# A change to a kernel

A Trainium2 kernel in raw Bass. Each change is traced through the code before it is run; then its result is given, and at the end why.

## The inputs

From the reference program:

~~~python
D_MODEL = 1024
BATCH = 1
SEQ = 512
DEPTH = 2
N_A = DEPTH // 2
N_B = DEPTH - N_A
HEAD_DIM = 64
MEM_LEN = 256
N_MEM_HEADS = 4
MEM_WIDTH = N_MEM_HEADS * HEAD_DIM
MIX_WIDTH = D_MODEL - MEM_WIDTH
CONV_CH = MIX_WIDTH
CONV_WIDTH = 31
N_FOX_HEADS = MIX_WIDTH // HEAD_DIM
D_FF = 2816
FFN_CONV_WIDTH = 3
BLOCK_Q = 128
RMS_EPS = 1e-6
LN_EPS = 1e-5
ROPE_THETA = 10000.0
N_SB_HEADS = D_MODEL // (2 * HEAD_DIM)
N_DSA_HEADS = D_MODEL // (2 * HEAD_DIM)
N_IDX_HEADS = 4
IDX_DIM = 64
DSA_TOPK_MAX = 256
N_DIFF_HEADS = D_MODEL // (2 * HEAD_DIM)
DIFF_DIM = HEAD_DIM
D_FF_2 = ((-(-8 * D_MODEL // 3)) + 255) // 256 * 256
SB_W = N_SB_HEADS * HEAD_DIM
DSA_W = N_DSA_HEADS * HEAD_DIM
EVEN_SPLITS = (SB_W, SB_W, SB_W, DSA_W, HEAD_DIM, HEAD_DIM, N_IDX_HEADS * IDX_DIM, IDX_DIM, N_IDX_HEADS)
EVEN_IN = sum(EVEN_SPLITS)
EVEN_OUT = SB_W + DSA_W
DIFF_W = N_DIFF_HEADS * 2 * DIFF_DIM
N_EVEN = (DEPTH + 1) // 2
N_ODD = DEPTH // 2
ALPHA = (2 * DEPTH) ** 0.25
def setup_inputs(seed=0):
    out = dict(first_inputs(seed))
    for name, value in second_inputs(seed + 1).items():
        if name != "x":
            out[name + "_2"] = value
    return out
def setup_inputs(seed=0):
    import zlib
    import numpy as np
    out = dict(_drawn_inputs(seed))
    spreads = {}
    factors = {'b_glu': 3.468,
     'ln_b': 3.742,
     'g_kv': 2.741,
     'g_mem': 8.0,
     'b_mod_2': 4.014,
     'lam_q1_2': 6.522,
     'lam_k1_2': 5.073,
     'lam_q2_2': 4.9,
     'lam_k2_2': 8.0,
     'subln_g_2': 22.841,
     'b_dw_f': 3.641}
    for name, (base, spread) in spreads.items():
        noise = np.random.default_rng([zlib.crc32(name.encode()), seed]).standard_normal(out[name].shape)
        drawn = base * np.exp(spread * noise) if base else spread * noise
        out[name] = jnp.asarray(drawn.astype(out[name].dtype))
    for name, factor in factors.items():
        out[name] = (out[name] * factor).astype(out[name].dtype)
    return out
~~~

## The kernel

This version passes the check below. Parts that the changes do not touch are left out, as marked.

~~~python
import itertools
import math
from contextlib import ExitStack
import concourse.bass as bass
from concourse import mybir
F32 = mybir.dt.float32
F32R = mybir.dt.float32r
B16 = mybir.dt.bfloat16
I32 = mybir.dt.int32
ACT = mybir.ActivationFunctionType
ALU = mybir.AluOpType
AX = mybir.AxisListType
P = 128
# ... lines 14 to 16 left out
QT = SEQ // P
MEM = 256
DH = 64
# ... lines 20 to 27 left out
OUT_BANK = 7
# ... lines 29 to 43 left out
MOD_STRIP = 1024
MOD_PARTS = 12
# ... lines 46 to 50 left out
def build(nc, a, out):
    ctx = ExitStack()
    with ctx:
        def sb(name, shape, dt=F32, where=ctx):
# ... lines 55 to 65 left out
        before = sb("before", [P, P])
# ... lines 67 to 81 left out
        probsT = sb("probsT", [P, 2, 2, SEQ])
        small = sb("small", [P, 128])
        eps_rms, eps_ln = small[:, 0:1], small[:, 1:2]
        neg_lam, gate_bias = small[:, 2:3], small[:, 3:4]
# ... lines 86 to 90 left out
        neg_max, row_sum, row_inv = small[:, 16:32], small[:, 32:48], small[:, 48:64]
# ... lines 92 to 113 left out
        row_of, rows = {}, 0
# ... lines 115 to 119 left out
        with ExitStack() as side:
            hH = sb("hH", [P, KD, SEQ], F32R, side)
            hL = sb("hL", [P, KD, SEQ], F32R, side)
# ... lines 123 to 140 left out
        with ExitStack() as main:
            gH = sb("gH", [P, KD, SEQ], F32R, main)
            gL = sb("gL", [P, KD, SEQ], F32R, main)
# ... lines 144 to 160 left out
            gate = sb("gate", [P, SEQ], F32, main)
# ... lines 162 to 171 left out
            chosen = sb("chosen", [P, QT, SEQ], F32, main)
# ... lines 173 to 179 left out
        ps = ctx.enter_context(nc.psum_tensor("ps", [P, 8, SEQ], F32))
# ... lines 181 to 187 left out
        def at(t, k, lo=0, hi=SEQ):
# ... lines 189 to 193 left out
            def __init__(self, name, engine):
                self.sem = ctx.enter_context(nc.semaphore(name))
                self.count = START
                self.engine = engine
                Signal.made.append(self)
# ... lines 199 to 219 left out
        scaled, normed, gate_ready = Signal("scaled", "dve"), Signal("normed", "dve"), Signal("gate_ready", "dve")
        heads_taken, rows_in = Signal("heads_taken", "act"), Signal("rows_in", "pe")
        summed, sums_in, turned_heads = Signal("summed", "pe"), Signal("sums_in", "pe"), Signal("turned_heads", "pe")
        logits_in, turned_in, value_in = Signal("logits_in", "pe"), Signal("turned_in", "pe"), Signal("value_in", "pe")
# ... lines 224 to 232 left out
        squares, roots, highs = Signal("squares", "act"), Signal("roots", "act"), Signal("highs", "act")
        swapped, gates = Signal("swapped", "act"), Signal("gates", "act")
        ff_pre, ff_silu, ff_high = Signal("ff_pre", "act"), Signal("ff_silu", "act"), Signal("ff_high", "act")
        staged, exp_in, turned_act = Signal("staged", "act"), Signal("exp_in", "act"), Signal("turned_act", "act")
# ... lines 237 to 241 left out
        parts, lows = Signal("parts", "dve"), Signal("lows", "dve")
# ... lines 243 to 262 left out
            def __init__(self, form, kt, pieces, width, tokens, gain):
                self.n, self.slot, self.part = len(Strip.made), len(Strip.made) % 2, len(Strip.made) % SLOTS
                Strip.made.append(self)
                self.form, self.kt, self.pieces, self.width, self.tokens, self.gain = form, kt, pieces, width, tokens, gain
                Strip.landed[self.slot] += 16 * len(pieces)
                self.all_landed = Strip.landed[self.slot]
                wide = -(-tokens // (2 * P)) if form == "B" else -(-width // P)
                self.tiles = [Tile(self, f) for f in range(wide)]
                self.size = kt * width
# ... lines 272 to 279 left out
            def __init__(self, strip, f):
                self.strip, self.f = strip, f
                self.bank = next(Tile.ring)
                self.slot = len(Tile.made) % 4
                Tile.made.append(self)
                self.done = tile_done.reserve(1) + 1
                self.free = bank_read[self.bank].reserve(1)
                self.read = self.free + 1
# ... lines 288 to 327 left out
            def __init__(self, form, count, kt, pieces, take, width=STRIP, tokens=SEQ, gain=None, order=None):
                self.form, self.kt, self.take = form, kt, take
                self.strips = [Strip(form, kt, pieces(s), width, tokens, gain(s) if gain else None) for s in range(count)]
                for s, st in enumerate(self.strips):
                    st.run, st.s = self, s
                loads.extend(self.strips)
                self.prepare, self.order, self.errands = None, order, no_errands
                take.attach(self)
# ... lines 336 to 413 left out
        def columns(w, lo, n, k0=0, kt=KD):
            return span(w.rearrange("(k p) c -> p k c", p=P)[:, k0:k0 + kt, :], lo, n)
        def plain(w, lo=0, k0=0, kt=KD):
# ... lines 417 to 420 left out
            def __init__(self, signal_high, signal_low, tiles, first=0):
                self.signal_high, self.signal_low, self.first, self.tiles = signal_high, signal_low, first, tiles
                self.high0, self.low0 = signal_high.reserve(tiles), signal_low.reserve(tiles)
# ... lines 424 to 460 left out
            def __init__(self, dst, scale=1.0):
                self.dst, self.scale = dst, scale
# ... lines 463 to 471 left out
            def __init__(self, dst, n=SEQ, first=0, scale=1.0):
                self.dst, self.n, self.first, self.scale = dst, n, first, scale
# ... lines 474 to 478 left out
            def __init__(self, dst, scale=lambda s: 1.0):
                self.dst, self.scale = dst, scale
# ... lines 481 to 484 left out
        class TakeValues(Take):
            def __init__(self, dst):
                self.dst = dst
# ... lines 488 to 491 left out
            def scalar_tile(self, act, tile):
                if tile.f == 0:
                    to, values = self.halves(tile)
                    act.wait_ge(tile_done.sem, tile.done)
                    act.activation(to, values, ACT.Copy).then_inc(bank_read[tile.bank].sem, 1)
            def vector_tile(self, dve, tile):
                if tile.f == 1:
                    to, values = self.halves(tile)
# ... lines 500 to 502 left out
            def __init__(self, dst, root):
                self.dst, self.root = dst, root
# ... lines 505 to 514 left out
            def __init__(self, layer):
                self.layer = layer
# ... lines 517 to 523 left out
            def __init__(self, dst, scale=lambda f: 1.0):
                self.dst, self.scale = dst, scale
# ... lines 526 to 576 left out
        class TakeResidual(Take):
            def __init__(self, gain=None, then=None, norm=None, aside=None, step0=0):
                self.gain, self.then, self.norm, self.aside, self.step0 = gain, then, norm, aside, step0
# ... lines 580 to 602 left out
            def vector_take(self, dve, s, st):
# ... lines 604 to 615 left out
                first, second = st.tiles
# ... lines 617 to 636 left out
                if self.then == "split":
                    for tile in st.tiles:
                        k = 2 * s + tile.f
                        x, mine = xT[:, k, :], hH[:, k, :].bitcast(F32)
# ... lines 641 to 646 left out
        class TakeGlu(Take):
# ... lines 648 to 650 left out
            def scalar_take(self, act, s, st):
                value, gate_in = st.tiles
# ... lines 653 to 656 left out
            def vector_take(self, dve, s, st):
                value, gate_in = st.tiles
# ... lines 659 to 687 left out
        class TakeFF(Take):
            def __init__(self, first, conv=None):
                self.first, self.conv = first, conv
# ... lines 691 to 769 left out
            def vector_plain(self, dve):
                for s, st in self.numbered():
                    gate_in, value = st.tiles
# ... lines 773 to 780 left out
            def __init__(self, first=0, tiles=KD):
                self.first, self.tiles = first, tiles
                self.gate = Gate(highs, lows, tiles, first)
# ... lines 784 to 795 left out
        def spread_quarters(pe, bank, src, row=0):
# ... lines 797 to 809 left out
            def __init__(self, take, columns=False):
                self.take, self.gate, self.columns = take, take.gate, columns
                self.summed0, self.root0 = summed.reserve(2 if columns else 1), roots.reserve(2 if columns else 1)
                self.inverted0 = inverted.reserve(1)
# ... lines 814 to 834 left out
        class NormParts(Parts):
# ... lines 836 to 871 left out
            def scalar(self, act):
# ... lines 873 to 880 left out
                for k in range(KD):
# ... lines 882 to 888 left out
                    else:
                        act.activation(xT[:, k, :], xT[:, k, :], ACT.Identity, bias=col(self.bname, self.k0 + k)
                                       ).then_inc(highs.sem, 1)
# ... lines 892 to 900 left out
            def low(self, dve, k):
                if self.modulated:
                    dve.wait_ge(plains.sem, self.plain0 + k + 1)
                    dve.tensor_tensor(hL[:, k, :], tmpA[:, k % 4, :], hH[:, k, :].bitcast(F32), ALU.subtract).then_inc(lows.sem, 1)
            def vector(self, dve):
                if self.bname:
# ... lines 907 to 918 left out
                    dve.reciprocal(quarter_std, quarter_var).then_inc(inverted.sem, 1)
                    dve.wait_ge(spread_out.sem, self.spread0 + 1)
                    self.centre(dve, 0)
                else:
                    dve.wait_ge(roots.sem, self.root0 + 1)
                    dve.reciprocal(quarter_inv, quarter_std).then_inc(inverted.sem, 1)
# ... lines 925 to 937 left out
        class Stage:
            apart = True
            def __init__(self):
                stages.append(self)
# ... lines 942 to 948 left out
            def __init__(self, prepare, *made, source=None, apart=False):
                super().__init__()
                self.prepare, self.runs, self.apart = prepare, made, apart
                self.sourceH, self.sourceL = source or (hH, hL)
                if isinstance(prepare, LateRoot):
                    made[0].prepare = prepare
# ... lines 955 to 966 left out
        class FeedForward(Stage):
            apart = False
# ... lines 969 to 1002 left out
            def __init__(self, q, k, values, out, ready, keys=SEQ, masked=True, row=None, blend=False, folded=False):
                self.folded = folded
                self.q, self.k, self.values, self.out, self.ready = q, k, values, out, ready
                self.keys, self.masked, self.row, self.blend = keys, masked, row, blend
                self.heads = 1 if blend else 2
        class PairGate:
            def __init__(self, pairs):
                self.order = [p.out for p in pairs]
                self.high0, self.low0 = highs.reserve(len(pairs)), lows.reserve(len(pairs))
            def high(self, pe, k):
                if k in self.order:
                    pe.wait_ge(highs.sem, self.high0 + self.order.index(k) + 1)
            def low(self, pe, k):
                if k in self.order:
                    pe.wait_ge(lows.sem, self.low0 + self.order.index(k) + 1)
        class Gates(Parts):
            def __init__(self, *gates):
                self.gates, self.gate = gates, self
            def high(self, pe, k):
                for g in self.gates:
                    g.high(pe, k)
            def low(self, pe, k):
# ... lines 1025 to 1037 stand in the diff
                self.gate = PairGate(pairs) if norm is None else norm.attach(pairs)
                self.taken0 = heads_taken.reserve(len(pairs)) if norm else 0
                self.before = [(bank_read[b], bank_read[b].count) for first in sets for b in (first, first + 1) if b < RING]
                self.plan(pace)
            def plan(self, pace):
                tiles = [t for run in self.fill for st in run.strips for t in st.tiles]
# ... lines 1044 to 1048 left out
                upto = pace or self.slots
                for s in range(self.slots):
# ... lines 1051 to 1053 left out
                self.copies, self.takes = [[] for _ in range(self.slots + 3)], [[] for _ in range(self.slots + 3)]
                done = 0
                for s in range(self.slots):
                    done += self.steps[s]
                    for t, end in zip(tiles, ends):
                        if done - self.steps[s] < end <= done:
                            self.copies[s + 1].append(t)
                            self.takes[s + t.strip.run.take.lag].append(t)
            def seen(self, t):
# ... lines 1063 to 1079 stand in the diff
                    lo = hh * DH
                    mm = pe.matmul(ps[:, bank + hh, 0:seen], pair.q[lo:lo + DH, qt * P:qt * P + P], pair.k[lo:lo + DH, 0:seen],
                                   start=True, stop=True)
                    if not pair.masked or pair.folded:
                        mm.then_inc(logits_in.sem, 1)
                if pair.masked and not pair.folded:
                    for hh in range(2):
                        pe.matmul(ps[:, bank + hh, seen - P:seen], ident16[:, :], causal16[:, :], start=False, stop=True,
                                  skip_group_check=True).then_inc(logits_in.sem, 1)
            def turn(self, pe, t):
                n, pair, qt = self.units[t]
                pe.wait_ge(scaled.sem, self.scaled0 + t + 1)
                for hh in range(pair.heads):
                    for k in range(self.seen(t) // P):
                        mm = pe.transpose(ps[:, self.bank(t) + hh, k * P:k * P + P], self.prob(t, hh)[:, k * P:k * P + P], ident[:, :])
                mm.then_inc(turned_in.sem, 1)
            def value(self, pe, t):
                n, pair, qt = self.units[t]
# ... lines 1098 to 1113 stand in the diff
                for run in self.fill:
                    for st in run.strips:
                        for tile in st.tiles:
                            yield from run.tile_steps(pe, tile, *self.source)
            def tensor(self, pe):
                for signal, count in self.before:
                    pe.wait_ge(signal.sem, count)
                fill, units = self.filling(pe), len(self.units)
                for s in range(self.slots):
                    half = -(-self.steps[s] // 2)
                    if s < units:
# ... lines 1125 to 1147 stand in the diff
                        for hh in range(2):
                            c = self.mine(s) + hh
                            act.wait_ge(max_in.sem, self.max0 + 2 * s + hh + 1)
# ... lines 1151 to 1162 stand in the diff
                            split_high(act, tile.strip.n + 2)
                    if self.norm:
                        self.norm.scalar_slot(act, s)
                    if self.beside:
# ... lines 1167 to 1172 stand in the diff
                    if s < units:
                        n, pair, qt = self.units[s]
                        seen, bank = self.seen(s), self.bank(s)
                        for hh in range(2):
                            c = self.mine(s) + hh
                            m = neg_max[:, c:c + 1]
                            dve.wait_ge(logits_in.sem, self.logits0 + 2 * s + hh + 1)
                            if pair.row is None:
                                dve.tensor_reduce(m, ps[:, bank + hh, 0:seen], AX.X, ALU.max, negate=True).then_inc(max_in.sem, 1)
                            else:
# ... lines 1183 to 1209 stand in the diff
                        self.beside.vector_slot(dve, s)
                if self.beside:
                    self.beside.vector_rest(dve)
# ... lines 1213 to 1226 stand in the diff
                self.norm = norm
            def high(self, pe, k):
                if k == 0:
                    pe.wait_ge(normed.sem, self.norm.normed0 + HeadNorm.FIRST)
                if k == 1:
# ... lines 1232 to 1235 left out
        class HeadNorm:
            FIRST = 6
            def attach(self, pairs):
                n = len(pairs)
# ... lines 1240 to 1242 left out
                self.heads = [range(0, self.FIRST), range(self.FIRST, n)]
# ... lines 1244 to 1247 left out
            def bank(self, n):
                return 2 * (n % 2) if n < self.FIRST else 13 - n
            def quarters(self, batch):
                return (acc, accq)[batch][:, 0:P]
            def mean(self, pe, batch):
                if batch == 0:
                    for signal, count in self.free:
                        pe.wait_ge(signal.sem, count)
                heads = self.heads[batch]
# ... lines 1257 to 1272 left out
            def take_scalar(self, act, n):
                act.activation(difQ[:, n, :], ps[:, OUT_BANK, :], ACT.Copy).then_inc(heads_taken.sem, 1)
# ... lines 1275 to 1281 left out
            def high(self, act, n):
                act.wait_ge(normed.sem, self.normed0 + n + 1)
                act.activation(gH[:, n, :], difK[:, n, :], ACT.Copy).then_inc(highs.sem, 1)
# ... lines 1285 to 1299 left out
            def invert(self, dve, batch):
                dve.wait_ge(roots.sem, self.root0 + batch + 1)
                dve.reciprocal(self.quarters(batch), self.quarters(batch)).then_inc(inverted.sem, 1)
# ... lines 1303 to 1307 left out
            def low(self, dve, n):
                dve.wait_ge(highs.sem, self.gate.high0 + n + 1)
                dve.tensor_tensor(gL[:, n, :], difK[:, n, :], gH[:, n, :].bitcast(F32), ALU.subtract).then_inc(lows.sem, 1)
# ... lines 1311 to 1329 left out
        class GateRows:
            def __init__(self, forget, mixed, first):
                self.forget, self.mixed, self.first = forget, mixed, first
            def load(self, pool):
# ... lines 1334 to 1336 left out
                for p in range(FOX // 2):
                    if p >= 2:
                        pool.wait_ge(max_in.sem, self.mixed.max0 + 8 * (self.first + p - 1))
                    for hh in range(2):
                        h = 2 * p + hh
                        pool.dma_start(gate_rows[:, p % 2, hh, :], gate_kept[h].partition_broadcast(P)).then_inc(rows_landed[p % 2], 16)
        class Tokens:
            def __init__(self, tiles, arrived, first):
                self.tiles, self.arrived, self.first = tiles, arrived, first
                self.root0, self.normed0 = roots.reserve(len(tiles)), normed.reserve(len(tiles))
# ... lines 1347 to 1353 left out
            def scale(self, dve):
                for t, (src, to) in enumerate(self.tiles):
                    c = self.first + t
                    dve.wait_ge(roots.sem, self.root0 + t + 1)
                    dve.reciprocal(tok_inv[:, c:c + 1], tok_std[:, c:c + 1])
                    dve.drain()
                    dve.tensor_scalar(to, src, tok_inv[:, c:c + 1], None, ALU.mult).then_inc(normed.sem, 1)
        class TokenGate:
            def __init__(self, tokens):
                self.tokens = tokens
                self.turned0 = turned_heads.reserve(KD)
                self.high0, self.low0 = highs.reserve(KD), lows.reserve(KD)
            def turn(self, pe, k):
                if k == 0:
                    pe.wait_ge(normed.sem, self.tokens.normed0 + QT)
                if k >= 2:
                    pe.wait_ge(lows.sem, self.low0 + k - 1)
                for t, (src, to) in enumerate(self.tokens.tiles):
                    last = pe.transpose(ps[:, 6 + k % 2, t * P:t * P + P], to[:, k * P:k * P + P], ident[:, :])
                last.then_inc(turned_heads.sem, 1)
# ... lines 1374 to 1389 left out
            def __init__(self):
                self.turned0, self.taken0 = turned_heads.reserve(KD), heads_taken.reserve(KD)
                self.turned = self.turned0 + KD
# ... lines 1393 to 1403 left out
            def __init__(self, tokens, raw_turn):
                self.tokens, self.raw_turn = tokens, raw_turn
                self.turned0 = turned_heads.reserve(KD // 2)
                self.high0, self.low0 = highs.reserve(KD // 2), lows.reserve(KD // 2)
# ... lines 1408 to 1430 left out
        class Modulation:
# ... lines 1432 to 1434 left out
            def __init__(self):
                self.summed0 = mod_summed.reserve(MOD_PARTS)
                self.formed0, self.turned0 = mod_formed.reserve(4 * MOD_PARTS), mod_turned.reserve(MOD_PARTS)
                self.rows0, self.taken0 = mod_rowed.reserve(MOD_PARTS), mod_taken.reserve(MOD_PARTS)
            def load(self, pool, first, parts):
                for n in range(first * KD, (first + parts) * KD):
# ... lines 1441 to 1443 left out
                    layer, lo = p // (MOD_PARTS // 2), p % (MOD_PARTS // 2) * MOD_STRIP
# ... lines 1445 to 1469 left out
            def turn(self, pe, p):
                pe.wait_ge(mod_rowed.sem, self.rows0 + p + 1)
                for c in range(self.TURNS):
                    last = pe.transpose(ps[:, self.BANK, c * P:c * P + P], mod_rows[:, c * P:c * P + P], ident[:, :])
                last.then_inc(mod_turned.sem, 1)
# ... lines 1475 to 1489 left out
            def __init__(self, modulation, first, parts):
                self.modulation, self.first, self.parts = modulation, first, parts
                self.adds, self.forms, self.turns, self.settles, self.biases = {}, {}, {}, {}, set()
# ... lines 1493 to 1550 left out
            def bank(self, j):
                return 7 - (j - self.BY_PE[0]) % 2
# ... lines 1553 to 1602 left out
            def __init__(self, conv):
                self.conv, self.gate = conv, Gate(highs, lows, NCONV)
                self.free = [(bank_read[b], bank_read[b].count) for b in range(2)]
                self.sums0, self.square0, self.summed0 = sums_in.reserve(1), squares.reserve(NCONV + 1), summed.reserve(NCONV)
                self.root0, self.part0 = roots.reserve(1), parts.reserve(NCONV)
                self.mean0, self.spread0, self.inverted0 = means.reserve(1), spread_out.reserve(2), inverted.reserve(1)
                self.plain0 = plains.reserve(NCONV)
# ... lines 1610 to 1671 left out
            def __init__(self, norm, pairs):
                self.norm, self.pairs, self.gate = norm, pairs, self
# ... lines 1674 to 1688 left out
            def __init__(self, glu, q_mem, mem):
                super().__init__()
                self.glu, self.q_mem, self.mem = glu, q_mem, mem
                self.x_tokens = Tokens([(tok_x[:, t, :], tok_n[t]) for t in range(QT)], x_in, 0)
                self.mem_tokens = Tokens([(tok_mem[t], tok_mem[t]) for t in range(2)], mem_in, QT)
                self.gate = TokenGate(self.x_tokens)
                self.raw_turn = RawTurn()
                self.mem_turn = MemTurn(self.mem_tokens, self.raw_turn)
                self.conv = Conv()
                self.norm = None
# ... lines 1699 to 1822 left out
            def __init__(self):
                self.ready0, self.made0 = angles_in.reserve(1), tables_made.reserve(1)
# ... lines 1825 to 1874 left out
        class Choose:
# ... lines 1876 to 1885 left out
            def tensor(self, pe, st):
                i = self.order[st.n]
                if i == 2:
# ... lines 1889 to 1893 left out
                    for n in (1, 2):
                        pe.wait_ge(rotated.sem, self.sparse.turned0 + n + 1)
                for n in self.scored_in.get(i, ()):
                    h, qt = self.units[n]
# ... lines 1898 to 1900 left out
                    lo, seen = h % 2 * DH, (qt + 1) * P
                    pe.matmul(ps[:, 6 + n % 2, 0:seen], ixQ[lo:lo + DH, h // 2, qt * P:qt * P + P], spK[lo:lo + DH, 1, 0:seen],
                              start=True, stop=True).then_inc(index_in.sem, 1)
            def scalar(self, act, st):
# ... lines 1905 to 1913 left out
                for n in self.scored_in.get(i, ()):
                    h, qt = self.units[n]
                    seen = (qt + 1) * P
                    act.wait_ge(index_in.sem, self.index0 + n + 1)
                    act.wait_ge(scored.sem, self.used0 + n - 3)
                    act.activation(angle[:, n % 4, 0:seen], ps[:, 6 + n % 2, 0:seen], ACT.Relu, scale=SCALE).then_inc(relus.sem, 1)
            def vector(self, dve, st):
# ... lines 1921 to 1924 left out
                for n in self.scored_in.get(i, ()):
                    h, qt = self.units[n]
                    seen = (qt + 1) * P
                    dve.wait_ge(relus.sem, self.relu0 + n + 1)
                    weight, to = spV[:, qt, DH + h:DH + h + 1], chosen[:, qt, 0:seen]
                    if h == 0:
                        dve.tensor_scalar(to, angle[:, n % 4, 0:seen], weight, None, ALU.mult).then_inc(scored.sem, 1)
                    else:
                        dve.scalar_tensor_tensor(to, angle[:, n % 4, 0:seen], weight, to, ALU.mult, ALU.add).then_inc(scored.sem, 1)
                    if qt == QT - 1:
                        dve.drain()
                if i == 3:
                    for qt in range(1, QT):
                        mine = chosen[:, qt, qt * P:qt * P + P]
                        dve.tensor_tensor(mine, mine, causal[:, :], ALU.add)
                    dve.drain()
                for _ in range(self.rounds_in.get(i, 0)):
                    self.round(dve)
            def round(self, dve):
                for qt in range(1, QT):
                    dve.max(top8[:, qt - 1, :], chosen[:, qt, 0:(qt + 1) * P])
                dve.drain()
                for qt in range(1, QT):
                    t = chosen[:, qt, 0:(qt + 1) * P]
                    dve.match_replace(t, top8[:, qt - 1, :], t, TAKEN)
                dve.drain()
            def rounds(self, dve, count):
                for _ in range(min(count, self.rounds_left)):
                    self.round(dve)
                self.rounds_left -= min(count, self.rounds_left)
            def finish(self, dve):
                for qt in range(1, QT):
                    t = chosen[:, qt, 0:(qt + 1) * P]
                    dve.tensor_scalar(t, t, LOWEST, MASKED, ALU.is_gt, ALU.mult)
        class Stick(Stage):
            apart = False
            FIRST = {0: 0, 1: 512, 3: 896, 2: 1024}
            PAIRS = 4
            def __init__(self, choose, runs):
                super().__init__()
                self.choose, self.runs = choose, runs
                self.free = {b: (bank_read[b], bank_read[b].count) for b in range(RING)}
                n = 2 * self.PAIRS
                self.z0, self.keep0, self.suffix0 = stick_z.reserve(n), stick_keep.reserve(n), stick_suffix.reserve(n)
                self.sum0, self.wt0, self.pv0 = stick_sum.reserve(2 * n), stick_wt.reserve(2 * n), stick_pv.reserve(self.PAIRS)
                self.gate = Gate(highs, lows, self.PAIRS)
            def z(self, h):
                return ps[:, 3 * h:3 * h + 3, :].rearrange("p b n -> p (b n)")
            def bank(self, i):
                return 7 - i % 2
# ... lines 1975 to 1978 left out
            def logits(self, pe, i):
# ... lines 1980 to 1982 left out
                for k, f in self.FIRST.items():
# ... lines 1984 to 1989 left out
                    for h in range(2):
                        lo = h * DH
# ... lines 1992 to 1997 left out
            def sums(self, pe, i, h):
                z, kept, later = self.z(h), keep[:, h, :], suffix[:, h, :]
# ... lines 2000 to 2006 left out
                add(z[:, 2 * P:4 * P], neg_ones, later[:, 0:2 * P]).then_inc(stick_sum.sem, 1)
# ... lines 2008 to 2011 left out
                add(z[:, one + 2 * P:one + 3 * P], neg_ones, later[:, 2 * P:3 * P]).then_inc(stick_sum.sem, 1)
            def values(self, pe, i):
                pe.wait_ge(stick_wt.sem, self.wt0 + 4 * i + 3)
                if i == 0:
                    self.taken(pe, self.runs[2])
                    pe.wait_ge(relus.sem, self.choose.relu0 + len(self.choose.units))
                if i >= 2:
                    pe.wait_ge(lows.sem, self.gate.low0 + i - 1)
                for k in range(QT):
# ... lines 2021 to 2023 left out
                    for h in range(2):
                        lo = i * P + h * DH
# ... lines 2026 to 2036 left out
            def take_high(self, act, i):
                act.wait_ge(stick_pv.sem, self.pv0 + i + 1)
                act.activation(gH[:, i, :], ps[:, self.bank(i), :], ACT.Copy).then_inc(highs.sem, 1)
            def scalar(self, act):
                fetch_table(act, ACT.Softplus)
                for i in range(self.PAIRS):
# ... lines 2043 to 2048 left out
                    for h in range(2):
                        for part, (lo, hi) in enumerate(((0, SEQ), (SEQ, 1280))):
                            act.wait_ge(stick_sum.sem, self.sum0 + 4 * i + 2 * h + part + 1)
                            act.activation(stick_w[:, h, lo:hi], self.z(h)[:, lo:hi], ACT.Exp).then_inc(stick_wt.sem, 1)
# ... lines 2053 to 2055 left out
            def add_later(self, dve, i, h):
                kept, later = keep[:, h, :], suffix[:, h, :]
# ... lines 2058 to 2064 left out
            def take_low(self, dve, i):
                dve.wait_ge(highs.sem, self.gate.high0 + i + 1)
                dve.tensor_tensor(gL[:, i, :], ps[:, self.bank(i), :], gH[:, i, :].bitcast(F32), ALU.subtract).then_inc(lows.sem, 1)
# ... lines 2068 to 2077 left out
        class Output(Stage):
            apart = False
            def __init__(self, norm):
                super().__init__()
                self.norm = norm
                self.turn0, self.act0, self.dve0 = turned_heads.reserve(KD), turned_act.reserve(QT), turned_dve.reserve(QT)
            def tensor(self, pe):
                self.norm.tensor(pe)
                for n in range(KD):
                    h, t = n // QT, n % QT
                    if n >= 4:
                        pe.wait_ge(turned_act.sem, self.act0 + (n - 3) // 2)
# ... lines 2090 to 2095 left out
            def scalar(self, act):
                self.norm.scalar(act)
                for n in range(1, KD, 2):
                    h, t = n // QT, n % QT
                    act.wait_ge(turned_heads.sem, self.turn0 + n + 1)
                    act.activation(tok_out[:, t, h * 512:h * 512 + 512], ps[:, n % 4, :], ACT.Copy).then_inc(turned_act.sem, 1)
# ... lines 2102 to 2107 left out
            def store(self, sp):
                for n in range(KD):
                    h, t = n // QT, n % QT
                    if n % 2:
                        sp.wait_ge(turned_act.sem, self.act0 + n // 2 + 1)
# ... lines 2113 to 2134 left out
        opening.norm = ConvNorm(opening.conv)
        mem_mixed.before.append((conv_begun, opening.conv.begun0 + NCONV))
        heads = (gH, gL)
# ... lines 2138 to 2179 left out
        mixed = Mixed([mem_pair(q_mem1[:, p, :], 1, p, 6 + p, made(ahead, 0, p)) for p in range(2)] + [fox_pair(p) for p in range(6)],
                      (3, 5), (rest,), pace=22, values_ready=fox_values_ready)
        rows, fox_mixed = GateRows(forget.take, mixed, 2), mixed
# ... lines 2183 to 2206 left out
        for run in even_runs:
            run.errands = choose
        stick = Stick(choose, stick_runs)
        def sparse_pair(p):
            return Pair(spQ[:, p, :], spK[:, 0, :], lambda k, hh: spV[:, k, 0:DH], 4 + p,
                        both(made(sparse_q, p // 2, p % 2), sparse_run.take.keys_ready), row="chosen", folded=True)
# ... lines 2213 to 2219 stand in the diff
        gated_ff(0, residual, last)
        w_o = a["w_in_odd_2"][0]
        def strip_pairs(first):
            return lambda s: pairs_of(w_o, 0, w_o, D)(first + s)
        def dif_take(first):
            return TakeRope(lambda s, f: (difK if f else difQ)[:, first + s, :], lambda f: 1.0 if f else SCALE)
# ... lines 2226 to 2230 left out
        def dif_row(p):
            def row(dve, hh, qt):
                if p == hh == qt == 0:
# ... lines 2234 to 2246 left out
        mixed = Mixed([dif_pair(p) for p in range(8)], (3, 5), (rest,), pace=24, values_ready=dif_values_ready, norm=HeadNorm())
# ... lines 2248 to 2275 left out
        def _(pool):
# ... lines 2277 to 2308 left out
            pool.wait_ge(value_in.sem, fox_mixed.value0 + len(fox_mixed.units))
            pool.wait_ge(max_in.sem, fox_mixed.max0 + 2 * len(fox_mixed.units))
# ... lines 2311 to 2362 left out
~~~

## The check

Each version is built for the chip and then run in the instruction-level simulator with its race detector on. The run must end, and the outputs must be finite and agree with the reference within bounds. A version can fail by a data race, a semaphore race, a deadlock, NaN or inf, wrong values, a read of memory that it has not written, or a refusal by the build. The simulator fills memory that was never written with NaN and refuses most reads of bytes that still belong to an earlier tile.

## Change 1, to the kernel above

~~~diff
--- before.py
+++ after.py
@@ -1025,13 +1025,20 @@
                 for g in self.gates:
                     g.low(pe, k)
         class Mixed(Stage):
-            def __init__(self, pairs, sets, fill=(), pace=None, values_ready=None, apart=False, source=(hH, hL), norm=None, beside=None):
+            def __init__(self, pairs, sets, fill=(), pace=None, values_ready=None, apart=False, source=(hH, hL), norm=None, beside=None,
+                         deep=None, deep_sets=None, outs=None, first_use=()):
                 super().__init__()
                 self.pairs, self.sets, self.fill, self.apart, self.source = pairs, sets, fill, apart, source
                 self.values_ready, self.norm, self.beside = values_ready, norm, beside
                 self.units = [(n, pair, qt) for n, pair in enumerate(pairs) for qt in range(QT)]
                 n = len(self.units)
-                self.slots = n + 3
+                self.deep, self.outs, self.first_use = n if deep is None else deep, outs or [OUT_BANK] * len(pairs), dict(first_use)
+                self.banks = [(sets if t < self.deep else deep_sets)[t % len(sets if t < self.deep else deep_sets)] for t in range(n)]
+                self.buffers = list(sets) + [b for b in deep_sets or () if b not in sets]
+                lags = [1 if t >= self.deep else 0 for t in range(n)]
+                self.slots = n + 3 + lags[-1]
+                self.scaled_at, self.turned_at, self.valued_at, self.taken_at = [[[t for t in range(n) if t + later + lags[t] == s]
+                                                                                  for s in range(self.slots + 2)] for later in (0, 1, 2, 3)]
                 self.logits0, self.max0, self.exp0 = logits_in.reserve(2 * n), max_in.reserve(2 * n), exp_in.reserve(2 * n)
                 self.scaled0, self.turned0, self.tact0 = scaled.reserve(n), turned_in.reserve(n), turned_act.reserve(n)
                 self.value0 = value_in.reserve(n)
@@ -1063,17 +1070,23 @@
                 n, pair, qt = self.units[t]
                 return (qt + 1) * P if pair.masked else pair.keys
             def bank(self, t):
-                return self.sets[t % len(self.sets)]
+                return self.banks[t]
+            def out(self, n):
+                return ps[:, self.outs[n], :]
             def prob(self, t, hh):
-                u = t % len(self.sets)
+                u = self.buffers.index(self.banks[t])
                 return tmpB[:, 2 * u + hh, :] if u < 2 else tmpA[:, hh, :]
             def mine(self, t):
                 return 2 * (t % 8)
             def logits(self, pe, t):
                 n, pair, qt = self.units[t]
                 seen, bank = self.seen(t), self.bank(t)
-                if t >= len(self.sets):
-                    pe.wait_ge(turned_act.sem, self.tact0 + t - len(self.sets) + 1)
+                used = [e for e in range(t) if self.banks[e] == bank]
+                if used:
+                    pe.wait_ge(turned_act.sem, self.tact0 + used[-1] + 1)
+                else:
+                    for signal, count in self.first_use.get(bank, ()):
+                        pe.wait_ge(signal.sem, count)
                 if qt == 0:
                     pair.ready(pe)
                 for hh in range(2):
@@ -1098,16 +1111,20 @@
                 pe.wait_ge(turned_act.sem, self.tact0 + t + 1)
                 if t == 0 and self.values_ready:
                     self.values_ready(pe)
-                if qt == 0 and n:
-                    if self.norm is None:
-                        pe.wait_ge(lows.sem, self.gate.low0 + n)
+                if qt == 0:
+                    used = [e for e in range(n) if self.outs[e] == self.outs[n]]
+                    if not used:
+                        for signal, count in self.first_use.get(self.outs[n], ()):
+                            pe.wait_ge(signal.sem, count)
+                    elif self.norm is None:
+                        pe.wait_ge(lows.sem, self.gate.low0 + used[-1] + 1)
                     else:
                         pe.wait_ge(heads_taken.sem, self.taken0 + n)
                 blocks = self.seen(t) // P
                 for k in range(blocks):
                     for hh in range(pair.heads):
                         lo, rows = (0, P) if pair.blend else (hh * DH, DH)
-                        mm = pe.matmul(ps[lo:lo + rows, OUT_BANK, qt * P:qt * P + P], pair.values(k, hh),
+                        mm = pe.matmul(self.out(n)[lo:lo + rows, qt * P:qt * P + P], pair.values(k, hh),
                                        probsT[:, t % 2, hh, k * P:k * P + P], start=(k == 0), stop=(k == blocks - 1))
                 mm.then_inc(value_in.sem, 1)
             def filling(self, pe):
@@ -1125,23 +1142,34 @@
                         self.logits(pe, s)
                     for _ in range(half):
                         next(fill)
-                    if 1 <= s <= units:
-                        self.turn(pe, s - 1)
-                    if 2 <= s <= units + 1:
-                        self.value(pe, s - 2)
+                    for t in self.turned_at[s]:
+                        self.turn(pe, t)
+                    for t in self.valued_at[s]:
+                        self.value(pe, t)
                     for _ in range(self.steps[s] - half):
                         next(fill)
                     if self.norm:
                         self.norm.tensor_slot(pe, s)
                     if self.beside:
                         self.beside.tensor_slot(pe, s)
+                if self.norm is None and self.outs[-2] != OUT_BANK:
+                    pe.wait_ge(lows.sem, self.gate.low0 + len(self.pairs) - 1)
                 if self.beside:
                     self.beside.tensor_rest(pe)
+            def copy_turned(self, act, t):
+                heads, seen, bank = self.units[t][1].heads, self.seen(t), self.bank(t)
+                act.wait_ge(turned_in.sem, self.turned0 + t + 1)
+                act.wait_ge(value_in.sem, self.value0 + t - 1)
+                act.activation(probsT[:, t % 2, 0:heads, 0:seen], ps[:, bank:bank + heads, 0:seen], ACT.Copy).then_inc(turned_act.sem, 1)
             def scalar(self, act):
                 units = len(self.units)
                 for s in range(self.slots + 1):
-                    if 3 <= s <= units + 2 and self.units[s - 3][2] == QT - 1:
-                        self.take_scalar(act, self.units[s - 3][0])
+                    for t in self.taken_at[s]:
+                        if self.units[t][2] == QT - 1:
+                            self.take_scalar(act, self.units[t][0])
+                    for t in self.turned_at[s]:
+                        if t >= self.deep:
+                            self.copy_turned(act, t)
                     if s < units:
                         n, pair, qt = self.units[s]
                         seen, bank = self.seen(s), self.bank(s)
@@ -1151,12 +1179,9 @@
                             to = self.prob(s, hh)[:, 0:seen]
                             act.activation(to, ps[:, bank + hh, 0:seen] if pair.row is None else to, ACT.Exp, bias=neg_max[:, c:c + 1],
                                            scale=1.0 if pair.row is None else -1.0, accum_out=row_sum[:, c:c + 1]).then_inc(exp_in.sem, 1)
-                    if 1 <= s <= units:
-                        t = s - 1
-                        heads, seen, bank = self.units[t][1].heads, self.seen(t), self.bank(t)
-                        act.wait_ge(turned_in.sem, self.turned0 + t + 1)
-                        act.wait_ge(value_in.sem, self.value0 + t - 1)
-                        act.activation(probsT[:, t % 2, 0:heads, 0:seen], ps[:, bank:bank + heads, 0:seen], ACT.Copy).then_inc(turned_act.sem, 1)
+                    for t in self.turned_at[s]:
+                        if t < self.deep:
+                            self.copy_turned(act, t)
                     for tile in self.copies[s]:
                         tile.strip.run.take.scalar_tile(act, tile)
                         if tile is tile.strip.tiles[-1]:
@@ -1167,6 +1192,22 @@
                         self.beside.scalar_slot(act, s)
                 if self.beside:
                     self.beside.scalar_rest(act)
+            def scale(self, dve, t):
+                n, pair, qt = self.units[t]
+                seen = self.seen(t)
+                c = self.mine(t)
+                first, second = self.prob(t, 0)[:, 0:seen], self.prob(t, 1)[:, 0:seen]
+                inv = row_inv[:, c:c + 2]
+                dve.wait_ge(exp_in.sem, self.exp0 + 2 * t + 2)
+                dve.reciprocal(inv, row_sum[:, c:c + 2])
+                dve.drain()
+                if pair.blend:
+                    dve.tensor_scalar(second, second, inv[:, 1:2], neg_lam, ALU.mult, ALU.mult)
+                    dve.drain()
+                    dve.scalar_tensor_tensor(first, first, inv[:, 0:1], second, ALU.mult, ALU.add).then_inc(scaled.sem, 1)
+                else:
+                    dve.tensor_scalar(first, first, inv[:, 0:1], None, ALU.mult)
+                    dve.tensor_scalar(second, second, inv[:, 1:2], None, ALU.mult).then_inc(scaled.sem, 1)
             def vector(self, dve):
                 units = len(self.units)
                 for s in range(self.slots + 1):
@@ -1183,27 +1224,16 @@
                                 row = chosen[:, qt, 0:seen] if pair.row == "chosen" else pair.row(dve, hh, qt)[:, 0:seen]
                                 dve.tensor_tensor_reduce(out=self.prob(s, hh)[:, 0:seen], in0=ps[:, bank + hh, 0:seen], in1=row, scale=-1.0,
                                                          scalar=-LOWEST, op0=ALU.add, op1=ALU.min, accum_out=m).then_inc(max_in.sem, 1)
-                    if 3 <= s <= units + 2 and self.units[s - 3][2] == QT - 1:
-                        self.take_vector(dve, self.units[s - 3][0])
+                    for t in self.taken_at[s]:
+                        if self.units[t][2] == QT - 1:
+                            self.take_vector(dve, self.units[t][0])
                     for tile in self.takes[s]:
                         tile.strip.run.take.vector_tile(dve, tile)
                     for tile in self.copies[s - 1] if s else ():
                         if tile is tile.strip.tiles[-1]:
                             split_low(dve, tile.strip.n + 2)
-                    if s < units:
-                        c = self.mine(s)
-                        first, second = self.prob(s, 0)[:, 0:seen], self.prob(s, 1)[:, 0:seen]
-                        inv = row_inv[:, c:c + 2]
-                        dve.wait_ge(exp_in.sem, self.exp0 + 2 * s + 2)
-                        dve.reciprocal(inv, row_sum[:, c:c + 2])
-                        dve.drain()
-                        if pair.blend:
-                            dve.tensor_scalar(second, second, inv[:, 1:2], neg_lam, ALU.mult, ALU.mult)
-                            dve.drain()
-                            dve.scalar_tensor_tensor(first, first, inv[:, 0:1], second, ALU.mult, ALU.add).then_inc(scaled.sem, 1)
-                        else:
-                            dve.tensor_scalar(first, first, inv[:, 0:1], None, ALU.mult)
-                            dve.tensor_scalar(second, second, inv[:, 1:2], None, ALU.mult).then_inc(scaled.sem, 1)
+                    for t in self.scaled_at[s]:
+                        self.scale(dve, t)
                     if self.norm:
                         self.norm.vector_slot(dve, s)
                     if self.beside:
@@ -1213,14 +1243,14 @@
             def take_scalar(self, act, n):
                 act.wait_ge(value_in.sem, self.value0 + QT * n + QT)
                 if self.norm is None:
-                    act.activation(gH[:, self.pairs[n].out, :], ps[:, OUT_BANK, :], ACT.Copy).then_inc(highs.sem, 1)
+                    act.activation(gH[:, self.pairs[n].out, :], self.out(n), ACT.Copy).then_inc(highs.sem, 1)
                 else:
                     self.norm.take_scalar(act, n)
             def take_vector(self, dve, n):
                 if self.norm is None:
                     k = self.pairs[n].out
                     dve.wait_ge(highs.sem, self.gate.high0 + n + 1)
-                    dve.tensor_tensor(gL[:, k, :], ps[:, OUT_BANK, :], gH[:, k, :].bitcast(F32), ALU.subtract).then_inc(lows.sem, 1)
+                    dve.tensor_tensor(gL[:, k, :], self.out(n), gH[:, k, :].bitcast(F32), ALU.subtract).then_inc(lows.sem, 1)
         class NormGate(PairGate):
             def __init__(self, norm, pairs):
                 super().__init__(pairs)
@@ -2213,7 +2243,8 @@
         def sparse_values_ready(pe):
             pe.wait_ge(sparse_values.sem, choose.values0 + 1)
             pe.wait_ge(lows.sem, stick.gate.low0 + 3)
-        mixed = Mixed([sparse_pair(p) for p in range(4)], (1, 3, 5), values_ready=sparse_values_ready)
+        mixed = Mixed([sparse_pair(p) for p in range(4)], (1, 3, 5), values_ready=sparse_values_ready, deep=0, deep_sets=(1, 3, 5),
+                      outs=[0, OUT_BANK, 0, OUT_BANK], first_use={5: [(lows, stick.gate.low0 + stick.PAIRS)]})
         mixed.before.append((stick_wt, stick.wt0 + 4 * stick.PAIRS))
         residual, last = TakeResidual(modulate(0, 2), "sums"), TakeResidual(modulate(0, 5), "sums")
         Products(Gates(stick.gate, mixed.gate), Run("A", 4, KD, plain(a["w_out_even_2"][0]), residual), source=heads)
~~~

### Trace

1. Diff inventory.
- Constructor: adds `deep`, `deep_sets`, `outs`, `first_use`; builds `banks`, `buffers`, `lags`, and the schedules `scaled_at`, `turned_at`, `valued_at`, `taken_at`; `slots` becomes `n + 3 + lags[-1]`.
- `bank`, `out`, `prob`: table lookups; `prob` picks tmpB or tmpA by `buffers.index`.
- `logits`: waits on `turned_act` of the last unit in that bank, else on `first_use`.
- `value`: output bank `outs[n]`; waits on `lows` of the last pair with that bank, else on `first_use`.
- `tensor`: loops over the schedules, plus a closing wait on `lows`.
- `scalar`: `copy_turned` runs before the Exp for deep units, after it otherwise.
- `vector`: scaling moves into `scale`, run from `scaled_at`.
- Takes read `self.out(n)`.
- Sparse call: deep=0, both sets (1,3,5), outs [0,7,0,7], `first_use` on key 5.

2. Do the other Mixed stages keep their behaviour? `deep` becomes n, all lags are 0 and slots is n+3. Scaling falls at s=t, turn at t+1, value at t+2, take at t+3, as in the removed conditions. `buffers` equals `sets`, and for distinct sets `index(sets[t % len])` is `t % len`. For sets (3,5), `used[-1]` at t=2 is 0, so the wait is tact0+1, equal to the old t-2+1. With `outs` all 7, `used[-1]+1` is n, the old lows count. `deep_sets` None is never indexed because t < deep. `outs[-2]` is 7, so no closing wait; it needs at least two pairs. The two printed calls besides the sparse one build 8 pairs each; the `mem_mixed` constructor is left out.

3. Sparse schedule: n = 16, slots = 20. Scale is at t+1, turn at t+2, value at t+3, take at t+4. The last take, t=15, is at s=19, inside `range(21)`. The lists hold 22 entries. PE runs s=0..19 and value(15) is at s=18. No index runs out and no unit is dropped.

4. Is there a cycle? Middle slot s=8. PE: logits(8) waits for turned_act of unit 5, which ACT copies in slot 7. turn(6) waits for scaled of unit 6, which DVE does in slot 7 after the slot 6 Exp. value(5) waits for the slot 7 copy. ACT slot 8: copy_turned(6) waits for turn(6), issued by PE after logits(8), which needs nothing from ACT slot 8. It also waits `value0 + 5`, that is value(4), in PE slot 7. Exp(8) waits for reduce(8), which sits first in DVE slot 8. DVE take of t=4 would need ACT's take in the same slot, earlier in ACT's order. Every wait reaches an earlier item, so no cycle.

5. Last slots: s=16 has no logits; turn(14), value(13). s=18: value(15) after copy(15), done in ACT slot 17. Take of t=15 at s=19 waits for value_in value0+16, reached at PE slot 18. Sound.

6. Do three probability buffers suffice with a longer life? Bank 1 gives tmpB[0:2], bank 3 tmpB[2:4], bank 5 tmpA[0:2]. Unit 3 rewrites unit 0's buffer by reduce(3), behind `logits_in`; logits(3) waited for turned_act of unit 0, which waited for the transposes of that buffer. Closed. The statistics use `2 * (t % 8)`, rewritten eight units later, well after scale at t+1.

7. probsT alternates by t % 2. Copy(t) waits value_in ≥ value0+t-1, so value(t-2) has completed. Closed for the new lag also.

8. A transitive order is lost at the start: formerly turn(0) in slot 1 waited for scaled, and DVE scaled only after its Stick work. Now logits(2) in slot 2 precedes turn(0). It writes banks 5 and 6. Stick's value bank is `7 - i % 2`: i=3 uses bank 6, read by take_high and then take_low. `first_use={5: [(lows, stick.gate.low0 + stick.PAIRS)]}` makes logits(2) wait for four lows. take_low(3) waits for high(3), so both readers of bank 6 are finished. Banks 1 to 5 belong to Stick's z, covering banks 0..5; the `before` entry waits for all 16 stick_wt increments, after the last Exp on z.

9. Bank 0 is newly used as an output. First written by value(0) in slot 3. It has no `first_use`, but it is z(0)'s bank and the same stick_wt wait covers its Exp reads; printed DVE take_low reads only bank 6 or 7. Some Stick lines are left out. Choose uses banks 6 and 7.

10. Bank 7 is first written by value(4), pair 1, with `used` empty and no `first_use`. Stick pairs 0 and 2 used bank 7. `sparse_values_ready` at t=0 waits lows ≥ low0+3, covering pair 2's read. This wait is earlier on the same PE queue, so bank 7 is free.

11. Reuse: value(8), pair 2, bank 0, waits lows low0+1. DVE takes pair 0 at slot 7; PE asks at slot 11. value(12) waits low0+2 for pair 1. During value(4) the takes read bank 0 while PE writes bank 7, so no shared bank. The low read follows the high read through `highs`.

12. Exit: the product tiles that follow may use bank 0, whose bank_read count knows nothing of pair 2. The closing `pe.wait_ge(lows.sem, self.gate.low0 + len(self.pairs) - 1)` is low0+3, so pair 2 has been read; DVE does it at slot 15. Banks 1..6: the last ACT copy is waited for by value(15). Bank 7 for pair 3 is guarded by PairGate on k=7 as before.

13. Accumulation flags: each 64-partition half of bank 0 starts at k=0 of every column block and finishes before the next qt on the same half. Halves lie in different quadrants, so no open group's bits are cleared, in line with the Trainium skill's PSUM page.

14. In-place scaling: `scale` recomputes `seen` for its own t, so no stale width; the reciprocal is followed by a drain. ACT reads and writes are the same forms with another bank index, legal for fp32 PSUM.

15. Forecast: no fault found. The riskiest new access is logits(2) into bank 6 before Stick's last take; the `first_use` wait on low0+4 closes it. Bank 0's handover is closed by the stick_wt wait and the closing lows wait. Remaining doubt lies in omitted Stick and `mem_mixed` lines. The version should pass.

Verdict before the run: it passes the check (chance of passing: 87 in 100).

### Result

The version failed with a data race.

~~~text
RaceCondition: Single-core race (core 0)
READ(chosen) without proper synchronization with prior op WRITE(chosen) which is DVE instruction #1437, but this READ is only synchronized with DVE instructions through #1436.
Prior Instruction I-19883 : DVE TensorScalarPtr out=[dt.float32@chosen_set+512:[[2048, 128], [1, 256]]] in=[dt.float32@chosen_set+512:[[2048, 128], [1, 256]], -300000000000000000000000000000000000000, -1267650600228229400000000000000] op0=AluOpType.is_gt reverse0=False op1=AluOpType.mult reverse1=False apply_transpose=False is_tensor_scalar_addr=False is_scalar_tensor_tensor=False is_tensor_tensor_scan=False negate_second_output=False 
Current Instruction I-19893 : DVE TENSOR_TENSOR_REDUCE_ADD_MIN wait:S[logits_in]>=99 out=[dt.float32@tmpB_set+1024:[[2048, 128], [1, 256]], dt.float32@small_set+18:[[128, 128], [1, 1]]] in=[dt.float32@ps_set+1536:[[4096, 128], [1, 256]], dt.float32@chosen_set+512:[[2048, 128], [1, 256]], 300000000000000000000000000000000000000, -1] isa_opcode=174 verify=True op_name=TENSOR_TENSOR_REDUCE_ADD_MIN rd1_en=True subdim=0 shape=CustomDveShape.TTSS imm2=0.0 row=2 perf_max=0 stateful=False 
~~~

## Trying a fix

The message pairs two DVE instructions. The prior one, #1437, is the in-place `is_gt` of `Choose.finish` on `chosen[:, 1, 0:256]` (offset 512). The current one is `reduce` for unit 1, head 0: bank 3 (`ps` offset 1536), `tmpB` offset 1024 and `small` column 18, since `mine(1)` is 2. Its `logits_in` wait orders it behind PE, not behind `finish`, which has no drain. Formerly slot 0 scaled unit 0, and the `dve.drain()` after the reciprocal stood between the two. With `deep=0`, `scaled_at` puts scale(0) in slot 1, after `reduce` of unit 1, so no drain separates them. The repair must complete the writes for qt 1 to 3 before any read. A drain closing `finish` does that at the producer, whatever the slot schedule.

~~~diff
--- before.py
+++ after.py
@@ -1987,4 +1987,5 @@
                     t = chosen[:, qt, 0:(qt + 1) * P]
                     dve.tensor_scalar(t, t, LOWEST, MASKED, ALU.is_gt, ALU.mult)
+                dve.drain()
         class Stick(Stage):
             apart = False
~~~

The drain follows all three writes of `finish` and precedes every `reduce` that reads `chosen`, so units 1, 2 and 3 are covered. It changes no semaphore count, bank or buffer, and it waits only for earlier DVE work, so it brings no cycle. The rows for qt 0 are not written by `finish`. The remaining risk is a later fault that this race hid, such as another omitted Stick line that relied on the old slot 0 scaling. Chance of passing: 88 in 100.

The patched version passed the check.

The run confirms that the closing `dve.drain()` removes the race and that no fault hidden behind it shows; the patched version was not run on a chip. The patch cures the missing order at its producer and keeps the later scaling, the bank table and the outputs. Units 2 and later already stood behind the drain of slot 1's scaling. The printed code shows no second place to mend.

## Why change 1 failed

The rule is the checker's: a DVE read needs the DVE write before it to be complete, and queue order alone does not give that. One thing that protected these lines before the change was a drain meant for something else, the one that guarded the reciprocal's result in slot 0; the `exp_in` wait ahead of it, met through slot 0's own reduces, was another. `round` closes with its own drain; `finish` relied on the scaling in slot 0.

On the chip, the Trainium skill's VectorE page measures stale same-engine reads between consecutive ops and says one intervening DVE op removes them. Here the qt 2 and qt 3 writes and two reduces intervene, so that measurement does not show a stale read at this place. The same page says that AWS's compiler treats such a read as needing a semaphore. Neither version was run on a chip, so whether a chip would read stale values here is not known.

The trace in hindsight. Step 1 recorded "scaling moves into `scale`, run from `scaled_at`" and did not list the drain that moved with it. Step 8 then observed that "a transitive order is lost at the start", but pursued PSUM banks and not SBUF. Step 14 looked at the drain as protection for the reciprocal's result. No step asked who last wrote `chosen`, which the reduces read through `row="chosen"`.

The printed code showed nearly all of it, the call of `finish` standing in left-out lines: `finish` has no closing drain, unlike `round`; the removed block holds `dve.drain()` under `if s < units`; step 3's own schedule, which holds, puts the scaling of t at t+1. Listing the DVE order from `finish` to the second unit's reduces would have exposed the missing order before the run.

The final step named bank 6 as the riskiest access and forecast a pass, resting on cross-engine waits. The patched version needed none of those waits changed.

To carry over. When a change delays a DVE block that contains a `drain()`, list every earlier DVE write, including those of the preceding stage, that a DVE read now reaches with neither a drain nor a semaphore wait on that write in between; the old drain may have ordered more than its own block.
